# A change to a kernel

A Trainium2 kernel in raw Bass. Each change is traced through the code before it is run; then its result is given, and at the end why.

## The inputs

From the reference program:

~~~python
D_MODEL = 1024
BATCH = 1
SEQ = 1024
DEPTH = 1
D_MIX = D_MODEL
D_REC = D_MIX // 2
N_REC_BLOCKS = 8
REC_BLOCK = D_REC // N_REC_BLOCKS
CONV_WIDTH = 4
RGLRU_C = 8.0
D_ATT = D_MIX - D_REC
HEAD_DIM = 64
N_HEADS = D_ATT // HEAD_DIM
Q_BLOCK = 128
D_IN_PROJ = 2 * D_REC + 3 * D_ATT + N_HEADS
N_EXPERTS = 32
TOP_K = 4
D_EXPERT = D_MODEL
SWIGLU_LIMIT = 7.0
SWIGLU_ALPHA = 1.702
EXPERT_BLOCK = 128
EPS = 1e-6
kernel_name = "hybrid_rglru_fox_moe_layer"
_drawn_inputs = setup_inputs
def setup_inputs(seed: int = 0) -> dict:
    key = jax.random.key(seed)
    ks = jax.random.split(key, 24)
    f32 = jnp.float32
    L = DEPTH
    def nrm(k, shape, scale):
        return jax.random.normal(k, shape, f32) * scale
    a0 = jax.random.uniform(ks[9], (L, D_REC), f32, 0.9, 0.999)
    sig = a0 ** (1.0 / RGLRU_C)
    rg_lambda = jnp.log(sig) - jnp.log1p(-sig)
    return {
        "x": nrm(ks[0], (BATCH, SEQ, D_MODEL), 1.0),
        "ln1_w": 1.0 + nrm(ks[1], (L, D_MODEL), 0.02),
        "w_in": nrm(ks[2], (L, D_MODEL, D_IN_PROJ), D_MODEL ** -0.5),
        "conv_w": nrm(ks[3], (L, CONV_WIDTH, D_REC), CONV_WIDTH ** -0.5),
        "conv_b": nrm(ks[4], (L, D_REC), 0.02),
        "w_rg_a": nrm(ks[5], (L, N_REC_BLOCKS, REC_BLOCK, REC_BLOCK), REC_BLOCK ** -0.5),
        "b_rg_a": nrm(ks[6], (L, D_REC), 0.02),
        "w_rg_i": nrm(ks[7], (L, N_REC_BLOCKS, REC_BLOCK, REC_BLOCK), REC_BLOCK ** -0.5),
        "b_rg_i": nrm(ks[8], (L, D_REC), 0.02),
        "rg_lambda": rg_lambda,
        "b_forget": jax.random.uniform(ks[10], (L, N_HEADS), f32, 1.0, 4.0),
        "q_norm_w": 1.0 + nrm(ks[11], (L, HEAD_DIM), 0.02),
        "k_norm_w": 1.0 + nrm(ks[12], (L, HEAD_DIM), 0.02),
        "rec_out_norm_w": 1.0 + nrm(ks[13], (L, D_REC), 0.02),
        "attn_out_norm_w": 1.0 + nrm(ks[14], (L, D_ATT), 0.02),
        "w_out": nrm(ks[15], (L, D_MIX, D_MODEL), D_MIX ** -0.5),
        "ln2_w": 1.0 + nrm(ks[16], (L, D_MODEL), 0.02),
        "w_router": nrm(ks[17], (L, D_MODEL, N_EXPERTS), D_MODEL ** -0.5),
        "b_router": nrm(ks[18], (L, N_EXPERTS), 0.01),
        "w_gate_up": nrm(ks[19], (L, N_EXPERTS, D_MODEL, 2 * D_EXPERT), D_MODEL ** -0.5),
        "b_gate_up": nrm(ks[20], (L, N_EXPERTS, 2 * D_EXPERT), 0.02),
        "w_down": nrm(ks[21], (L, N_EXPERTS, D_EXPERT, D_MODEL), D_EXPERT ** -0.5),
        "b_down": nrm(ks[22], (L, N_EXPERTS, D_MODEL), 0.02),
    }
def setup_inputs(seed=0):
    import zlib
    import numpy as np
    out = dict(_drawn_inputs(seed))
    spreads = {}
    factors = {'b_rg_a': 4.714,
     'b_rg_i': 4.983,
     'q_norm_w': 2.759,
     'k_norm_w': 2.759,
     'b_gate_up': 6.825,
     'b_down': 7.832}
    for name, (base, spread) in spreads.items():
        noise = np.random.default_rng([zlib.crc32(name.encode()), seed]).standard_normal(out[name].shape)
        drawn = base * np.exp(spread * noise) if base else spread * noise
        out[name] = __import__('jax').numpy.asarray(drawn.astype(out[name].dtype))
    for name, factor in factors.items():
        out[name] = (out[name] * factor).astype(out[name].dtype)
    return out
~~~

## The kernel

This version passes the check below. Parts that the changes do not touch are left out, as marked.

~~~python
from contextlib import ExitStack
import concourse.bass as bass
from concourse import mybir
P = 128
D = 1024
S = 1024
T = S // P
KT = D // P
DR = 512
CT = DR // P
H, HD = 8, 64
TAPS = 4
E_, TOPK = 32, 4
CHUNK = 256
NB = CHUNK // P
# ... lines 16 to 20 left out
ITEMS = E_ + TOPK * S // CHUNK
# ... lines 22 to 27 left out
AX = mybir.AxisListType
# ... lines 29 to 33 left out
        self.eng, self.sem, self.n = eng, sem, 0
# ... lines 35 to 38 left out
def stage_a(nc, m, a):
    with ExitStack() as ctx:
        def at(name, shape, dt, off):
            return nc.alloc_sbuf_tensor_at("A_" + name, shape, dt, offset=m.base + off)
        def sem(name):
            m.done_sems.append(nc.alloc_semaphore(name="A_" + name))
            return m.done_sems[-1]
        def psum(name, shape):
            return ctx.enter_context(nc.psum_tensor("A_" + name, shape, F32))
# ... lines 48 to 52 left out
        w_hi = [at(f"w_hi{i}", [P, KT, P], F32R, o + 4 * KIB * (3 + i)) for i in range(2)]
# ... lines 54 to 131 left out
        block = ctx.enter_context(nc.Block())
# ... lines 133 to 192 left out
        def _(act):
            step = Chain(act, act_step)
            def split_hi(n):
                act.wait_ge(w_in_s[n % 3], 16 * (n // 3 + 1))
                if n < 16:
                    if n >= 2:
                        act.wait_ge(proj_s, n - 1)
                    act.activation(w_hi[n % 2][:], w_st[n % 3][:], ACT.Copy).then_inc(whi_s, 1)
# ... lines 201 to 234 left out
            def recur(c):
# ... lines 236 to 240 left out
                for b in range(2):
                    r, o_ = slice(b * HD, (b + 1) * HD), (b + 1) % 2 * HD
# ... lines 243 to 323 left out
        def _(dve):
            step = Chain(dve, dve_step)
            def split_lo(n):
                dve.wait_ge(whi_s, n + 1)
                hi = w_hi[n % 2][:] if n < 16 else v_hi[:, :, (n - 16) * P:(n - 15) * P]
                lo = w_lo[n % 2][:] if n < 16 else v_lo[:, :, (n - 16) * P:(n - 15) * P]
                dve.tensor_tensor(lo, w_st[n % 3][:], f32(hi), ALU.subtract).then_inc(wlo_s, 1)
# ... lines 331 to 352 left out
            def h_part(g):
                half, k = g // KT, g % KT
                dve.wait_ge(h_hi_s, g + 1)
                dve.scalar_tensor_tensor(out=h_lo[:, k, half * 512:(half + 1) * 512], in0=p_g[g % 2][:, g // 2 % 2, :],
                                         scalar=ln1[:, k:k + 1], in1=f32(h_hi[:, k, half * 512:(half + 1) * 512]),
                                         op0=ALU.mult, op1=ALU.subtract).then_inc(h_lo_s, 1)
# ... lines 359 to 408 left out
            for n in range(16):
# ... lines 410 to 435 left out
                elif n == 10:
                    log1p_exp(T * H, 2)
                    dve.tensor_tensor(m.logf[:], z, zlog, ALU.subtract).then_inc(logf_s, 1)
# ... lines 439 to 466 left out
            dve.tensor_tensor(rs[:], rs[:], rs_b[0:NR, :], ALU.subtract).then_inc(rest_s, 1)
            dve.wait_ge(mid_s, 1)
            dve.tensor_tensor(rs_b[64:64 + NR, :], rs[:], rs_b[32:32 + NR, :], ALU.subtract).then_inc(rest_s, 1)
            dve.wait_ge(c_hi_s, 1)
            dve.tensor_tensor(c_row[:], c_row[:], m.c_b[0:H, :], ALU.subtract).then_inc(c_rest, 1)
            dve.wait_ge(c_mid_s, 1)
            step(dve.tensor_tensor(m.c_b[64:64 + H, :], c_row[:], m.c_b[32:32 + H, :], ALU.subtract))
# ... lines 474 to 476 left out
        def _(pe):
            def three(out, hi, lo, xhi, xlo, first, last):
                pe.matmul(out, hi, xhi, start=first, stop=False)
                pe.matmul(out, hi, xlo, start=False, stop=False)
                return pe.matmul(out, lo, xhi, start=False, stop=last)
# ... lines 482 to 495 left out
            def project(n, half, k):
                r = slice(half * 512, (half + 1) * 512)
                return three(p_in[n % 2][:, half, :], w_hi[n % 2][:, k, :], w_lo[n % 2][:, k, :],
# ... lines 499 to 535 left out
            def gates(c):
# ... lines 537 to 542 left out
                for half in range(2):
                    for g, w in enumerate((wa, wi)):
                        for b in range(2):
                            r, o_ = slice(b * HD, (b + 1) * HD), (b + g) % 2 * HD
# ... lines 547 to 574 left out
            for n in range(2, 16):
                project_all(n)
                if n <= 8 and n % 2 == 0:
                    gates(n // 2 - 1)
# ... lines 579 to 591 left out
            for t in range(T):
                if t >= 4:
                    pe.wait_ge(v_act, t - 3)
                for k in range(KT):
                    r = slice(t * P, (t + 1) * P)
# ... lines 597 to 604 left out
def stage_b(nc, m, a):
    with ExitStack() as ctx:
        def at(name, shape, dt, off):
            return nc.alloc_sbuf_tensor_at("B_" + name, shape, dt, offset=m.base + off)
        def sem(name):
            return ctx.enter_context(nc.semaphore("B_" + name))
# ... lines 611 to 620 left out
        p_s = [ctx.enter_context(nc.psum_tensor(f"B_p_s{i}", [P, S], F32)) for i in range(2)]
        p_t = ctx.enter_context(nc.psum_tensor("B_p_t", [P, S], F32))
        p_o = [ctx.enter_context(nc.psum_tensor(f"B_p_o{i}", [P, DR], F32)) for i in range(2)]
# ... lines 624 to 644 left out
        def rows_of(q, side):
            i = blocks[q][side]
            return slice(i * P, (i + 1) * P)
        def out_at(side):
            return 2 * P * side
        def home_of(n):
            return p_o[1] if n % 4 >= 2 else p_t
# ... lines 652 to 655 left out
        def spread_home(h):
            if h < 2:
                return [p_s[h][:, 0:512], p_s[h][:, 512:S]]
            return [p_t[:, 0:512], p_t[:, 512:S]] if h % 2 == 0 else [p_o[0][:], p_o[1][:]]
        block = ctx.enter_context(nc.Block())
# ... lines 661 to 669 left out
        def _(pe):
# ... lines 671 to 680 left out
            def score_pair(n):
# ... lines 682 to 688 left out
                for c0 in range(0, L, 512):
                    c1 = min(c0 + 512, L)
                    for e in range(2):
                        r = slice(e * HD, (e + 1) * HD)
# ... lines 693 to 828 left out
        def _(dve):
# ... lines 830 to 835 left out
            def subtract(n):
# ... lines 837 to 846 left out
                dve.tensor_tensor_reduce(out=tile_of(n)[:, 0:L], in0=p_s[n % 2][:, 0:L], in1=c_key[:, h, 0:L],
                                         scale=1.0, scalar=-3.0e38, op0=ALU.subtract, op1=ALU.max,
# ... lines 849 to 876 left out
            subtract(0)
            subtract(1)
            key_rows(4)
            subtract(2)
            subtract(3)
# ... lines 882 to 884 left out
            for u in range(NU):
                n = 4 * u
                inverse(n + 2)
                if u + 1 < NU:
                    subtract(n + 4)
                    subtract(n + 5)
# ... lines 891 to 893 left out
                if u + 1 < NU:
                    subtract(n + 6)
                    subtract(n + 7)
# ... lines 897 to 902 left out
                if u % 2 and u // 2 < KT - 2:
                    k = u // 2
                    dve.wait_ge(wo_hi_s, k + 1)
                    dve.tensor_tensor(m.wo_lo[:, k, :], wo_raw[:, k, :], f32(m.wo_hi[:, k, :]),
                                      ALU.subtract).then_inc(wo_lo_s, 1)
# ... lines 908 to 911 left out
def stage_c(nc, m, a):
    with ExitStack() as ctx:
        def at(name, shape, dt, off):
            return nc.alloc_sbuf_tensor_at("C_" + name, shape, dt, offset=m.base + off)
        def sem(name):
            return ctx.enter_context(nc.semaphore("C_" + name))
# ... lines 918 to 931 left out
        p_m = [ctx.enter_context(nc.psum_tensor(f"C_p_m{i}", [P, 512], F32)) for i in range(2)]
        p_o = [ctx.enter_context(nc.psum_tensor(f"C_p_o{i}", [P, D], F32)) for i in range(2)]
        p_l = [ctx.enter_context(nc.psum_tensor(f"C_p_l{i}", [P, E_], F32)) for i in range(2)]
# ... lines 935 to 943 left out
        block = ctx.enter_context(nc.Block())
# ... lines 945 to 969 left out
        def _(pool):
            step = Chain(pool, pool_step)
            pool.wait_ge(mix_lo_s, CT)
            for ap, pattern, base, mult in ((m.iota_e, [[1, E_]], 0, 0), (m.iota_lo, [[1, P], [0, GROUP]], 0, 0),
                                            (m.iota_hi, [[1, NB * (ITEMS + 1)], [0, GROUP]], 0, 0),
                                            (m.row_no, [[P, T], [0, TOPK]], 1, 1),
                                            (m.spare, [[0, ITEMS + 1], [P, NB]], S, 1), (m.item_no, [[0, 1]], 0, 1),
                                            (m.limit, [[-FINE, NV + 1]], WIDTHS[1] + FINE, 0),
                                            (m.fulls, [[CHUNK, S // CHUNK]], CHUNK, 0)):
# ... lines 979 to 984 left out
            step(pool.memset(m.limit[:, 0:1], float(CHUNK)))
# ... lines 986 to 990 left out
        def _(act):
# ... lines 992 to 1000 left out
            for g in range(2 * CT):
                c, half = g % CT, g // CT
                r = slice(half * 512, (half + 1) * 512)
# ... lines 1004 to 1022 left out
        def _(dve):
            step = Chain(dve, dve_step)
            for c in range(CT):
                dve.wait_ge(mix_hi_s, c + 1)
                dve.tensor_tensor(mix_lo[:, c, :], m.rec[:, c, :], f32(mix_hi[:, c, :]), ALU.subtract).then_inc(mix_lo_s, 1)
            for half in range(2):
                r = slice(half * 512, (half + 1) * 512)
# ... lines 1030 to 1033 left out
                if half == 0:
                    for i in range(2):
                        k = KT - 2 + i
                        dve.wait_ge(wo_hi_s, i + 1)
                        dve.tensor_tensor(m.wo_lo[:, k, :], wo_raw[:, k, :], f32(m.wo_hi[:, k, :]),
                                          ALU.subtract).then_inc(wo_lo_s, 1)
                for c in range(CT):
                    dve.wait_ge(mix_hi_s, CT + 4 * half + c + 1)
                    dve.tensor_tensor(mix_lo[:, CT + c, r], m.att[:, c, r], f32(mix_hi[:, CT + c, r]),
                                      ALU.subtract).then_inc(mix_lo_s, 1)
            dve.wait_ge(in_s, 48)
            def logits(t):
# ... lines 1046 to 1048 left out
                q = slice(TOPK * t, TOPK * (t + 1))
# ... lines 1050 to 1054 left out
                step(dve.tensor_reduce(m.chosen_b[:, t, :], m.picked[:, q, :].rearrange("p k e -> p e k"), AX.X, ALU.max))
# ... lines 1056 to 1075 left out
        def _(pe):
            def part(t, ks):
                r = slice(t * P, (t + 1) * P)
                for half in range(2):
                    w = slice(half * 512, (half + 1) * 512)
# ... lines 1081 to 1141 left out
def stage_d(nc, m, a):
    NI = ITEMS + 1
    SLOTB = NB * NI
# ... lines 1145 to 1149 left out
    with ExitStack() as ctx:
# ... lines 1151 to 1163 left out
        def sem(name):
            return ctx.enter_context(nc.semaphore("D_" + name))
        ex, esum = at("ex", [P, T, TOPK], F32), at("esum", [P, T], F32)
        cnt, full, rem = (at(n, [P, E_], F32) for n in ("cnt", "full", "rem"))
        four = at("four", [P, S // CHUNK, E_], F32)
# ... lines 1169 to 1186 left out
        p_pos = ctx.enter_context(nc.psum_tensor("D_p_pos", [P, T, E_], F32))
        p_cnt = ctx.enter_context(nc.psum_tensor("D_p_cnt", [P, E_], F32))
        p_row = ctx.enter_context(nc.psum_tensor("D_p_row", [P, SLOTB], F32))
        p_gate = ctx.enter_context(nc.psum_tensor("D_p_gate", [P, 2, SLOTB], F32))
        p_b = ctx.enter_context(nc.psum_tensor("D_p_b", [P, 32, E_], F32))
        p_eid = ctx.enter_context(nc.psum_tensor("D_p_eid", [P, P], F32))
        p_warm = ctx.enter_context(nc.psum_tensor("D_p_warm", [P, 4 * P], F32))
# ... lines 1194 to 1196 left out
        bias_in, bias_mm, bias_s = sem("bias_in"), sem("bias_mm"), sem("bias_s")
        eid_s, eid_mm, items_s = sem("eid_s"), sem("eid_mm"), sem("items_s")
        rows_in_s, zeroed, idx_s = sem("rows_in_s"), sem("zeroed"), sem("idx_s")
        block = ctx.enter_context(nc.Block())
        @block.sync
        def _(sp):
# ... lines 1203 to 1205 left out
            e = sp.value_load(m.items[0:1, 0:1], min_val=0, max_val=E_ - 1)
# ... lines 1207 to 1209 left out
        def _(pool):
# ... lines 1211 to 1214 left out
            pool.tensor_copy(m.first_idx[:], m.rows_in[:, 0:NB]).then_inc(idx_s, 1)
            pool.wait_ge(idx_s, 1)
            for b in range(NB):
                pool.indirect_dma_start(m.first_rows[:, b, :], None, m.h2_d,
                                        bass.IndirectOffsetOnAxis(ap=m.first_idx[:, b:b + 1], axis=0),
                                        bounds_check=token_max, oob_is_err=False).then_inc(m.gathered, 16)
        @block.scalar
        def _(act):
# ... lines 1223 to 1225 left out
            act.activation(m.bias[:], p_b[:, 0:24, :].rearrange("p j e -> p e j"), ACT.Copy).then_inc(bias_s, 1)
        @block.vector
        def _(dve):
            step = Chain(dve, dve_step)
            dve.tensor_tensor(ex[:], m.top8[:, :, 0:TOPK], m.top8[:, :, 0:1].to_broadcast([P, T, TOPK]),
                              ALU.subtract).then_inc(gap_s, 1)
            dve.wait_ge(pos_mm, 1)
            step(dve.tensor_copy(cnt[:], p_cnt[:]))
            step(dve.tensor_tensor(four[:], cnt[:].unsqueeze(1).to_broadcast([P, S // CHUNK, E_]),
                                   m.fulls[:].unsqueeze(2).to_broadcast([P, S // CHUNK, E_]), ALU.is_ge))
            step(dve.tensor_reduce(full[:], four[:].rearrange("p q e -> p e q"), AX.X, ALU.add))
            step(dve.scalar_tensor_tensor(out=rem[:], in0=full[:], scalar=-float(CHUNK), in1=cnt[:],
# ... lines 1238 to 1240 left out
            step(dve.tensor_tensor(kind[:], over[:, 1:NV + 1, :], over[:, 0:NV, :], ALU.subtract))
# ... lines 1242 to 1248 left out
            step(dve.tensor_reduce(eid[:], over[:, 0:NV, :].rearrange("p v e -> p (v e)"), AX.X, ALU.add))
# ... lines 1250 to 1252 left out
            step(dve.tensor_scalar(full_rows[:], full[:], float(CHUNK), None, ALU.mult))
            step(dve.tensor_tensor(start[:], upto[:], share[:], ALU.subtract))
            step(dve.tensor_scalar(base_full[:], start[:, 0, :], float(CHUNK), None, ALU.mult))
            step(dve.tensor_tensor(start[:, 0, :], start[:, 0, :], full[:], ALU.add))
            step(dve.tensor_tensor(start[:], start[:], kind[:], ALU.mult))
            step(dve.tensor_reduce(jump[:], start[:].rearrange("p v e -> p e v"), AX.X, ALU.add))
            step(dve.scalar_tensor_tensor(out=jump[:], in0=jump[:], scalar=float(CHUNK), in1=base_full[:],
                                          op0=ALU.mult, op1=ALU.subtract))
            step(dve.tensor_tensor(jump[:], jump[:], full_rows[:], ALU.subtract))
# ... lines 1262 to 1271 left out
            step(dve.tensor_reduce(dest[:], slot_of[:], AX.X, ALU.add))
# ... lines 1273 to 1282 left out
            for g in range(0, NG, BATCH):
                at_g = slice(g, g + BATCH)
# ... lines 1285 to 1289 left out
            step(dve.tensor_reduce(esum[:], ex[:], AX.X, ALU.add))
# ... lines 1291 to 1299 left out
            step(dve.tensor_tensor(ex_lo[:], ex_q, ex_hi[:], ALU.subtract))
            for g in range(0, NG, BATCH):
                at_g = slice(g, g + BATCH)
# ... lines 1303 to 1312 left out
            step(dve.scalar_tensor_tensor(out=m.gates[:], in0=p_gate[:, 0, :], scalar=1.0 / UP, in1=low_part[:],
# ... lines 1314 to 1352 left out
def stage_e(nc, m, a, fast):
    SW, SX = (2.0 ** 8, 2.0 ** 4) if fast else (1.0, 2.0 ** 12)
    S1 = SW * SX
# ... lines 1356 to 1358 left out
    tag = "E" if fast else "G"
    NC = 12
    NG = 8
    CW = 256
    RI = 4
    RING = 6
    NP = 4
    FREE = 2
# ... lines 1367 to 1370 left out
    with ExitStack() as ctx:
        def at(name, shape, dt, off):
            return nc.alloc_sbuf_tensor_at(tag + "_" + name, shape, dt, offset=m.base + off)
        def sem(name):
            return ctx.enter_context(nc.semaphore(tag + "_" + name))
        w_st = m.w_st if fast else [at(f"w_st{i}", [P, KT, 2 * CW], F32, 16 * KIB * i) for i in range(NSLOT)]
        o = 16 * NSLOT
        if fast:
            hi_at, lo_at = [o + 4 * i for i in range(RI)] + [180, 184], [o + 4 * (RI + i) for i in range(RI)] + [194, 198]
            w_hi = [at(f"w_hi{i}", [P, KT, CW], F16, hi_at[i] * KIB) for i in range(RING)]
            w_lo = [at(f"w_lo{i}", [P, KT, CW], F16, lo_at[i] * KIB) for i in range(RING)]
        o += 8 * RI
        if fast:
            x_hi, x_lo = (at(n, [P, KT, CHUNK], F16, (o + 4 * i) * KIB) for i, n in enumerate(("x_hi", "x_lo")))
        else:
            x_f = at("x_f", [P, KT, CHUNK], F32, o * KIB)
        o += 8
        a_f = at("a_f", [P, KT, CHUNK], F32, o * KIB)
        if fast:
            a_hi, a_lo = (at(n, [P, KT, CHUNK], F16, (o + 4 * i) * KIB) for i, n in enumerate(("a_hi", "a_lo")))
        rows = at("rows", [P, NB, D], F32, 144 * KIB)
        y_t = at("y_t", [P, KT, CHUNK], F32, 152 * KIB)
        y_rows = at("y_rows", [P, NB, D], F32, 160 * KIB)
        gate, sig, up = ([at(f"{n}{i}", [P, 2, CHUNK], F32, (168 + 4 * q + 2 * i) * KIB) for i in range(2)]
                         for q, n in enumerate(("gate", "sig", "up")))
        bias = at("bias", [P, 24], F32, 202 * KIB)
        gates = at("gates", [P, NB], F32, 202 * KIB + 128)
        idx_in = at("idx_in", [P, NB], U32, 202 * KIB + 192)
        idx_out = at("idx_out", [P, NB], U32, 202 * KIB + 256)
        total, total_all, peak, peak_min = (at(n, [P, NC], F32, 203 * KIB + 64 * i)
                                            for i, n in enumerate(("total", "total_all", "peak", "peak_min")))
        warm = at("warm", [P, 1], F32, 202 * KIB + 704)
        out_of = at("out_of", [P, 4], F32, 202 * KIB + 512)
        ln2 = at("ln2", [P, KT], F32, 202 * KIB + 576)
        ln2_peak = at("ln2_peak", [P, 1], F32, 202 * KIB + 640)
        p_g, p_u, p_d, p_t = ([ctx.enter_context(nc.psum_tensor(f"{tag}_{n}{i}", [P, 2, 256], F32)) for i in range(2)]
                              for n in ("p_g", "p_u", "p_d", "p_t"))
        w_in = m.w_in if fast else [sem(f"w_in{i}") for i in range(NSLOT)]
        hi_s, lo_s, gu_mm, d_mm = sem("hi_s"), sem("lo_s"), sem("gu_mm"), sem("d_mm")
# ... lines 1410 to 1416 stand in the diff
        peak_s, fold_s, ln2_in, judge_s, bad_s, bad_mm = (sem(n) for n in (
            "peak_s", "fold_s", "ln2_in", "judge_s", "bad_s", "bad_mm"))
        x_out_s = x_lo_s if fast else x_hi_s
        down_hi_s, down_lo_s, down_peak_s, act_s, act_hi_s = (sem(n) for n in (
            "down_hi_s", "down_lo_s", "down_peak_s", "act_s", "act_hi_s"))
        def staged(c):
            return w_st[slot(c)][:, :, part(c) * CW:(part(c) + 1) * CW]
        def blocks(w):
            return -(-w // P)
        def x_step(w):
            return NP // (2 * blocks(w))
        def x_bank(g, first):
            return p_d[g - 2] if first and g >= 2 else p_t[g % 2]
        def halves(w):
            return fast and w >= HALVES
# ... lines 1432 to 1434 left out
        def border(eng, v):
            return eng.value_load(m.bounds[0:1, v:v + 1], min_val=0, max_val=ITEMS - 1)
        def early_borders(eng):
            return [border(eng, v) for v in range(EARLY)] if fast else []
        def by_class(eng, n_items, early, body):
            if not fast:
                with eng.Fori(0, n_items) as i:
                    body(i, CHUNK)
# ... lines 1443 to 1459 left out
        def expert(eng, i):
            return eng.value_load(m.items[0:1, bass.ds(i, 1)], min_val=0, max_val=E_ - 1)
        def count(eng):
            return eng.value_load((m.n_items if fast else m.n_redo)[0:1, 0:1], min_val=1 if fast else 0, max_val=ITEMS - 1)
        def if_any(eng, n_items, body):
            if fast:
                body()
            else:
                with eng.If(n_items > 0):
                    body()
        block = ctx.enter_context(nc.Block())
        @block.sync
        def _(sp):
            def load(e, q):
                sp.dma_start(w_st[q][:], weights_of(a, e, q)).then_inc(w_in[q], 16)
            if fast:
# ... lines 1476 to 1479 left out
            n_items = count(sp)
            def run():
                if fast:
# ... lines 1483 to 1502 left out
                def load_down(i, e_next):
                    sp.wait_ge(down_lo_s, NP * i + 2)
                    load(e_next, 4)
                    sp.wait_ge(down_lo_s, NP * i + 4)
                    load(e_next, 5)
                if fast:
                    n_wide = sp.value_load(m.n_wide[0:1, 0:1], min_val=0, max_val=ITEMS - 1)
# ... lines 1510 to 1516 left out
                    with sp.If(n_items - 1 > n_wide):
                        with sp.Fori(n_wide, n_items - 1) as i:
# ... lines 1519 to 1523 left out
                else:
                    with sp.Fori(0, n_items - 1) as i:
# ... lines 1526 to 1529 left out
                        sp.wait_ge(d_mm, NP * i + 2)
                        load(e_next, 4)
                        sp.wait_ge(d_mm, NP * i + 4)
                        load(e_next, 5)
                once, ahead = sp.snap(16 * n_items), sp.snap(16 * n_items + 16)
                for q in range(NSLOT):
                    sp.wait_ge(w_in[q], ahead if fast and q < 2 else once)
                sp.sem_inc(gone_s, 1)
            if_any(sp, n_items, run)
        @block.gpsimd
        def _(pool):
            def gather(i, k):
                pool.tensor_copy(idx_in[:], m.rows_in[:, bass.ds(i * NB, NB)]).then_inc(idx_s, 1)
                pool.wait_ge(idx_s, k)
                pool.sem_inc(gone_s, 1)
                for b in range(NB):
                    pool.indirect_dma_start(rows[:, b, :], None, m.h2_d, bass.IndirectOffsetOnAxis(ap=idx_in[:, b:b + 1], axis=0),
                                            bounds_check=token_max, oob_is_err=False).then_inc(gathered, 16)
            token_max = pool.to_reg(S - 1)
            def send(i):
                pool.wait_ge(y_rows_s, FREE + NP * i + 2)
                pool.sem_inc(gone_s, 1)
                for b in range(NB):
                    pool.indirect_dma_start(a.out[0], bass.IndirectOffsetOnAxis(ap=idx_out[:, b:b + 1], axis=0),
                                            y_rows[:, b, :], None, bounds_check=token_max, oob_is_err=False,
                                            compute_op=ALU.add).then_inc(scattered, 16)
            n_items = count(pool)
# ... lines 1557 to 1562 stand in the diff
                    pool.sem_inc(cleared, 1)
                    pool.sem_inc(idx_s, 1)
                    pool.sem_inc(gone_s, 1)
                else:
                    pool.memset(rows[:], 0.0).then_inc(cleared, 1)
                    pool.wait_ge(cleared, 1)
                    gather(0, 1)
                pool.iota(idx_out[:], pattern=[[P, NB]], base=S, channel_multiplier=1).then_inc(cleared, 1)
                pool.wait_ge(cleared, 2)
                pool.memset(warm[:], 0.0).then_inc(warm_s, 1)
                pool.wait_ge(warm_s, 1)
                pool.memset(gates[:], 0.0).then_inc(gates_s, 1)
                pool.wait_ge(gates_s, 1)
                pool.memset(y_t[:], 0.0).then_inc(yt_s, FREE)
                pool.wait_ge(yt_s, FREE)
                pool.memset(y_rows[:], 0.0).then_inc(y_rows_s, FREE)
                pool.wait_ge(y_rows_s, FREE)
                pool.sem_inc(gate_s, FREE)
                pool.sem_inc(up_s, FREE)
                pool.wait_ge(x_mm, NP)
                pool.wait_ge(gathered, 16 * NB)
                gather(1, 2)
                def body(i, w):
                    send(i)
                    pool.tensor_copy(gates[:], m.gates[:, bass.ds(i * NB, NB)]).then_inc(gates_s, 1)
                    pool.wait_ge(x_mm, NP * (i + 2))
                    pool.wait_ge(gathered, 16 * NB * (i + 2))
                    gather(i + 2, 2 * i + 3)
                    pool.wait_ge(scattered, 16 * NB * (i + 1))
                    pool.tensor_copy(idx_out[:], m.rows_out[:, bass.ds(i * NB, NB)]).then_inc(idx_s, 1)
                    pool.wait_ge(idx_s, 2 * i + 4)
# ... lines 1594 to 1602 stand in the diff
                act.activation(w_hi[r][:], staged(c), ACT.Copy, scale=SW).then_inc(hi_s if c < NG else down_hi_s, 1)
            def x_part(i, g, w, first=False):
                act.wait_ge(x_mm, NP * i + x_step(w) * (g + 1))
                k0, b = 4 * (g % 2), g // 2
                n = min(w - b * P, P)
                act.activation((x_hi if fast else x_f)[:, k0:k0 + 4, b * P:b * P + n],
                               x_bank(g, first)[:].rearrange("p a (b n) -> p (a b) n", n=P)[:, :, 0:n], ACT.Copy, scale=SX
                               ).then_inc(x_hi_s, x_step(w))
            def y_part(i, j, nb):
                act.wait_ge(y_mm, NP * i + (j + 2) % NP + 1)
                if j == 0:
                    act.wait_ge(scattered, 16 * NB * (i + 1))
                act.wait_ge(gates_s, i + (2 if j < 2 else 1))
                for b in range(nb):
                    ins = act.activation(y_rows[:, b, j * CW:(j + 1) * CW], p_t[j % 2][:, b, :], ACT.Copy,
                                         scale=gates[:, b:b + 1])
                ins.then_inc(y_rows_s, 1)
            any_items = None if fast else count(act)
            def run():
                if fast:
                    act.wait_ge(w_in[slot(0)], 16)
                    split_hi(0, 0)
                for g in range(NP):
                    x_part(0, g, CHUNK, True)
                if fast:
# ... lines 1628 to 1630 left out
                n_items = count(act)
                early = early_borders(act)
                def body(i, w):
                    def sigmoid(j):
                        act.wait_ge(gate_s, FREE + NP * i + j + 1)
                        act.activation(sig[j % 2][:, :, 0:w], gate[j % 2][:, :, 0:w], ACT.Sigmoid, scale=ALPHA / S1
                                       ).then_inc(sig_s, 1)
                    def y_bias(j):
                        if j == 0:
                            act.wait_ge(bias_s, i + 1)
                        act.wait_ge(d_mm, NP * i + j + 1)
                        if fast and not halves(w) and j % 2 == 1:
                            act.sem_inc(down_lo_s, 2)
# ... lines 1644 to 1648 left out
                    def activated_hi(j):
                        act.wait_ge(act_s, NP * i + j + 1)
# ... lines 1651 to 1657 left out
                    for c in range(NG):
# ... lines 1659 to 1667 left out
                        else:
                            act.wait_ge(gu_mm, NG * i + c + 1)
                            if fast:
# ... lines 1671 to 1673 left out
                        if c < 2:
                            y_part(i, 2 + c, NB)
# ... lines 1676 to 1680 left out
                    for g in range(2, 2 * blocks(w)):
                        x_part(i + 1, g, w)
                    y_bias(0)
                    if halves(w):
                        act.wait_ge(gu_mm, NG * i + NG)
                        next_hi(1)
                    y_bias(1)
                    if halves(w):
                        next_hi(2)
                    y_bias(2)
                    y_part(i, 0, blocks(w))
                    if halves(w):
                        next_hi(3)
# ... lines 1694 to 1707 stand in the diff
                    largest()
                dve.scalar_tensor_tensor(out=w_lo[r][:], in0=staged(c), scalar=SW, in1=w_hi[r][:],
                                         op0=ALU.mult, op1=ALU.subtract,
                                         accum_out=total[:, c:c + 1]).then_inc(lo_s if c < NG else down_lo_s, 1)
                if not first:
                    largest()
            def fold(k, wide):
                dve.wait_ge(fold_s, 2 * k)
                dve.wait_ge(peak_s, NG * k)
                dve.wait_ge(down_peak_s, NP * (k + 1) if wide else NP)
                dve.tensor_tensor(total_all[:], total_all[:], total[:], ALU.add).then_inc(fold_s, 1)
                dve.tensor_tensor(peak_min[:], peak_min[:], peak[:], ALU.min).then_inc(fold_s, 1)
            def x_part(i, g, w, first=False):
# ... lines 1721 to 1732 stand in the diff
                if fast:
                    dve.memset(total_all[:], 0.0).then_inc(fold_s, 1)
                    dve.memset(peak_min[:], 1.0).then_inc(fold_s, 1)
                    dve.memset(total[:, NG:NC], 0.0).then_inc(down_peak_s, 2)
                    dve.memset(peak[:, NG:NC], 1.0).then_inc(down_peak_s, 2)
                    split_lo(1, 0, 0, True)
                    for g in range(NP):
                        x_part(0, g, CHUNK, True)
                    for c in range(1, RI):
                        split_lo(c + 1, c, c, True)
                def body(i, w):
                    e = expert(dve, i)
                    dve.wait_ge(yt_s, FREE + NP * i)
# ... lines 1746 to 1748 left out
                    dve.tensor_copy(bias[:, 16:24], of_expert[:, 16:24]).then_inc(bias_s, 1)
                    def clip_gate(j):
                        if j == 0:
                            dve.wait_ge(bias_s, i + 1)
# ... lines 1753 to 1757 left out
                    def gate_times_sig(j):
                        dve.wait_ge(sig_s, NP * i + j + 1)
# ... lines 1760 to 1768 left out
                    def product(j):
                        dve.wait_ge(prod_s, NP * i + j + 1)
                        dve.wait_ge(up_s, FREE + NP * i + j + 1)
                        if j == 0:
                            dve.wait_ge(d_mm, NP * i)
# ... lines 1774 to 1777 left out
                    def activated_lo(j):
                        dve.wait_ge(act_hi_s, NP * i + j + 1)
                        dve.scalar_tensor_tensor(out=a_lo[:, 2 * j:2 * j + 2, 0:w], in0=up[j % 2][:, :, 0:w],
                                                 scalar=SA / S1 / S1, in1=a_hi[:, 2 * j:2 * j + 2, 0:w],
                                                 op0=ALU.mult, op1=ALU.subtract).then_inc(a_s, 1)
                    for c in range(NG):
# ... lines 1784 to 1789 left out
                        if halves(w):
                            cc = c + RI
                            split_lo(NG * i + cc + 1 if cc < NG else NP * i + cc - NG + 1, cc, ring(cc, w))
                            if c % 2 == 1:
                                activated_lo(j)
                        elif fast:
# ... lines 1796 to 1799 left out
                        if c % 2 == 0:
                            gate_times_sig(j)
                    if halves(w):
                        fold(i + 1, True)
                        dve.wait_ge(fold_s, 2 * (i + 2))
                    if halves(w):
                        x_part(i + 1, 0, w)
                        x_part(i + 1, 1, w)
                        split_lo(NG * (i + 1) + 1, 0, 0, True)
                        x_part(i + 1, 2, w)
                        x_part(i + 1, 3, w)
                        for c in range(1, RI):
                            split_lo(NG * (i + 1) + c + 1, c, c, True)
                    elif fast:
# ... lines 1814 to 1819 stand in the diff
                        dve.wait_ge(judge_s, k)
                    dve.wait_ge(fold_s, 2 * (n_items + 1))
                    dve.wait_ge(ln2_in, 16)
                    judge(dve.tensor_scalar(total_all[:], total_all[:], 0.0, 0.0, ALU.mult, ALU.is_equal), 1)
                    judge(dve.tensor_reduce(out_of[:, 1:2], peak_min[:], AX.X, ALU.min), 2)
                    judge(dve.tensor_reduce(ln2_peak[:], ln2[:], AX.X, ALU.max, apply_absolute_value=True), 3)
                    judge(dve.tensor_scalar(out_of[:, 2:3], ln2_peak[:], LN_HIGH, None, ALU.is_gt), 4)
                    judge(dve.tensor_scalar(out_of[:, 3:4], ln2_peak[:], LN_LOW, None, ALU.is_lt), 5)
                    judge(dve.tensor_reduce(out_of[:, 0:1], total_all[:], AX.X, ALU.add), 6)
# ... lines 1829 to 1834 stand in the diff
            if_any(dve, n_items, run)
        @block.tensor
        def _(pe):
            def turn_rows(i, g, w, free=None):
                if g == 0:
                    pe.wait_ge(gathered, 16 * NB * (i + 1))
                if free:
                    free()
                bank = x_bank(g, free is None)
                for q in range(4):
                    k = 4 * (g % 2) + q
                    ins = pe.transpose(bank[:, q // 2, (q % 2) * P:(q % 2 + 1) * P],
                                       rows[:, g // 2, k * P:(k + 1) * P], m.ident[:])
                ins.then_inc(x_mm, x_step(w))
            def turn_y(i, j, w):
                nb = blocks(w)
                if j < 2:
                    pe.wait_ge(yt_s, FREE + NP * i + j + 1)
                    pe.wait_ge(x_out_s, NP * (i + 1) + x_step(w) * (2 * nb - 1 + j))
                else:
                    pe.wait_ge(yt_s, FREE + NP * i + j - 3)
                    pe.wait_ge(y_rows_s, FREE + NP * i + j - 3)
                for b in range(nb):
                    for h in range(2):
                        ins = pe.transpose(p_t[j % 2][:, b, h * P:(h + 1) * P],
                                           y_t[:, 2 * j + h, b * P:(b + 1) * P], m.ident[:])
# ... lines 1861 to 1870 stand in the diff
                                  m.ident_b[:].unsqueeze(1).to_broadcast([P, 4, P]), start=True, stop=True)
                def body(i, w):
                    def split_chunk(c, banks, hi, lo, k0=0, k1=KT):
                        for h in range(2):
                            for k in range(k0, k1):
                                o_ = banks[:, h, 0:w]
                                wh = w_hi[ring(c, w)][:, k, h * P:(h + 1) * P]
                                wl = w_lo[ring(c, w)][:, k, h * P:(h + 1) * P]
                                pe.matmul(o_, wh, hi[:, k, 0:w], start=h == 0 and k == 0, stop=False,
                                          skip_group_check=True)
                                pe.matmul(o_, wh, lo[:, k, 0:w], start=False, stop=False, skip_group_check=True)
                                ins = pe.matmul(o_, wl, hi[:, k, 0:w], start=False, stop=k == KT - 1,
                                                skip_group_check=True)
                        if k1 == KT:
                            ins.then_inc(gu_mm if c < NG else d_mm, 1)
                    def whole_chunk(c, banks, x, k0=0, k1=KT):
                        for h in range(2):
                            for k in range(k0, k1):
# ... lines 1889 to 1892 left out
                    pe.wait_ge(x_out_s, NP * (i + 1))
                    for c in range(NG):
                        j = c // 2
                        pe.wait_ge(gate_s if c % 2 == 0 else up_s, NP * i + j + 1)
                        banks = (p_g if c % 2 == 0 else p_u)[j % 2]
                        if fast:
                            pe.wait_ge(lo_s, NG * i + c + 1)
                            split_chunk(c, banks, x_hi, x_lo)
# ... lines 1901 to 1903 left out
                        if c < 2:
                            turn_y(i, 2 + c, CHUNK)
                    for g in range(2):
                        turn_rows(i + 1, g, w, lambda: pe.wait_ge(y_rows_s, FREE + NP * i + 1 + g))
                    def down(j, k0=0, k1=KT):
                        if halves(w):
                            split_chunk(NG + j, p_d[j % 2], a_hi, a_lo, k0, k1)
                        else:
                            whole_chunk(NG + j, p_d[j % 2], a_f, k0, k1)
                    def down_lo_sy(j):
                        if halves(w):
                            pe.wait_ge(down_lo_s, NP * i + j + 1)
                        else:
                            pe.wait_ge(w_in[slot(NG + j)], 16 * (i + 1))
                        pe.wait_ge(yt_s, NP * i + j + 1)
                    down_lo_sy(0)
                    pe.wait_ge(a_s, NP * i + 3)
# ... lines 1921 to 1923 left out
                    pe.wait_ge(a_s, NP * i + 4)
                    down(0, 6, KT)
                    for g in range(2, 2 * blocks(w)):
                        turn_rows(i + 1, g, w, lambda: pe.wait_ge(x_out_s, NP * (i + 1) + g - 1))
                    down(1, 6, KT)
                    for j in range(2, NP):
# ... lines 1930 to 1932 left out
                by_class(pe, n_items, early, body)
                turn_y(n_items, 2, CHUNK)
                turn_y(n_items, 3, CHUNK)
                if fast:
# ... lines 1937 to 1941 left out
def build(nc, a, stages="ABCDEF"):
# ... lines 1943 to 1965 left out
    NI = ITEMS + 1
    o = 188 * KIB
    m.bias = at("bias", [P, E_, 24], F32, o)
    m.rows_in = at("rows_in", [P, NB * NI], U32, o + 3 * KIB)
    m.rows_out = at("rows_out", [P, NB * NI], U32, o + 3 * KIB + 512)
    m.gates = at("gates", [P, NB * NI], F32, o + 4 * KIB)
    m.items = at("items", [1, NI + 1], I32, o + 4 * KIB + 512)
    m.bounds = at("bounds", [1, NV], I32, o + 5 * KIB)
    m.n_items = m.bounds[:, NV - 1:NV]
# ... lines 1975 to 1989 left out
    m.iota_lo, m.iota_hi = table("iota_lo", [P, P, GROUP], F16), table("iota_hi", [P, NB * NI, GROUP], F16)
    m.row_no = table("row_no", [P, T * TOPK], F16)
    m.spare = table("spare", [P, NI, NB], F32)
    m.item_no, m.limit = table("item_no", [P, 1], F32), table("limit", [P, NV + 1], F32)
    m.fulls = table("fulls", [P, S // CHUNK], F32)
# ... lines 1995 to 1997 left out
    m.first_rows = at("first_rows", [P, NB, D], F32, 144 * KIB)
    m.first_idx = at("first_idx", [P, NB], U32, 202 * KIB + 192)
    o = 204 * KIB
    m.row_sum = at("row_sum", [P, T * H], F32, o + 2304)
    m.c_b = at("c_b", [3 * 32, S], BF16, 188 * KIB)
    m.sel = at("sel", [3 * 32, H], BF16, o + 2880)
    if "A" in stages:
        stage_a(nc, m, a)
        nc.clear_and_free_semaphores(m.done_sems)
        with nc.Block():
            pass
    if "B" in stages:
        stage_b(nc, m, a)
    if "C" in stages:
        stage_c(nc, m, a)
    with ExitStack() as ctx:
# ... lines 2014 to 2019 stand in the diff
            stage_e(nc, m, a, True)
            stage_e(nc, m, a, False)
    return m
_INS = ["x", "ln1_w", "w_in", "conv_w", "conv_b", "w_rg_a", "b_rg_a", "w_rg_i", "b_rg_i", "rg_lambda", "b_forget",
        "q_norm_w", "k_norm_w", "rec_out_norm_w", "attn_out_norm_w", "w_out", "ln2_w", "w_router", "b_router",
        "w_gate_up", "b_gate_up", "w_down", "b_down"]
def kernel(**inputs):
    import numpy as np
    import concourse.bacc as bacc
    from concourse.bass_utils import run_bass_kernel_spmd
    nc = bacc.Bacc("TRN2", target_bir_lowering=False, num_devices=1)
    arrays, args = {}, Memory()
    for name in _INS:
# ... lines 2033 to 2039 left out
~~~

## The check

Each version is built for the chip and then run in the instruction-level simulator with its race detector on. The run must end, and the outputs must be finite and agree with the reference within bounds. A version can fail by a data race, a semaphore race, a deadlock, NaN or inf, wrong values, a read of memory that it has not written, or a refusal by the build. The simulator fills memory that was never written with NaN and refuses most reads of bytes that still belong to an earlier tile.

## Change 1, to the kernel above

~~~diff
--- before.py
+++ after.py
@@ -1410,7 +1410,7 @@
         gate_s, up_s, yt_s, y_rows_s = sem("gate_s"), sem("up_s"), sem("yt_s"), sem("y_rows_s")
         sig_s, prod_s, a_s = sem("sig_s"), sem("prod_s"), sem("a_s")
         x_mm, x_hi_s, x_lo_s, y_mm = sem("x_mm"), sem("x_hi_s"), sem("x_lo_s"), sem("y_mm")
-        gathered, scattered = m.gathered if fast else sem("gathered"), sem("scattered")
+        gathered, scattered = (m.gathered, m.scattered) if fast else (sem("gathered"), sem("scattered"))
         bias_s, gates_s, idx_s = sem("bias_s"), sem("gates_s"), sem("idx_s")
         restored = sem("restored")
         cleared, gone_s, warm_s = sem("cleared"), sem("gone_s"), sem("warm_s")
@@ -1557,6 +1557,8 @@
             early = early_borders(pool)
             def run():
                 if not fast:
+                    pool.wait_ge(m.scattered, 16 * NB * (n_sent + 1))
+                    pool.sem_inc(gone_s, 1)
                     pool.dma_start(a.out[0], m.x2_d).then_inc(restored, 16)
                     pool.wait_ge(restored, 16)
                 if fast:
@@ -1594,9 +1596,15 @@
                 by_class(pool, n_items, early, body)
                 send(n_items)
                 pool.wait_ge(gathered, 16 * NB * (n_items + 2))
-                pool.wait_ge(scattered, 16 * NB * (n_items + 1))
+                if not fast:
+                    pool.wait_ge(scattered, 16 * NB * (n_items + 1))
                 pool.sem_inc(gone_s, 1)
+            if not fast:
+                n_sent = pool.value_load(m.n_items[0:1, 0:1], min_val=1, max_val=ITEMS - 1)
             if_any(pool, n_items, run)
+            if not fast:
+                pool.wait_ge(m.scattered, 16 * NB * (n_sent + 1))
+                pool.sem_inc(gone_s, 1)
         @block.scalar
         def _(act):
             def split_hi(c, r):
@@ -1694,14 +1702,12 @@
                     y_bias(3)
                     y_part(i, 1, blocks(w))
                 by_class(act, n_items, early, body)
-                y_part(n_items, 2, NB)
-                y_part(n_items, 3, NB)
             if_any(act, any_items, run)
         @block.vector
         def _(dve):
             def split_lo(k, c, r, first=False):
                 def largest():
-                    dve.tensor_reduce(peak[:, c:c + 1], w_hi[r][:, :, 0:8], AX.XY, ALU.max,
+                    dve.tensor_reduce(peak[:, c:c + 1], w_hi[r][:, :, 0:1], AX.XY, ALU.max,
                                       apply_absolute_value=True).then_inc(peak_s if c < NG else down_peak_s, 1)
                 dve.wait_ge(hi_s if c < NG else down_hi_s, k)
                 if first:
@@ -1721,12 +1727,10 @@
                 dve.wait_ge(x_hi_s, NP * i + x_step(w) * (g + 1))
                 b = g // 2
                 n = min(w - b * P, P)
-                for h in range(2):
-                    q = 4 * (g % 2) + 2 * h
-                    r = (slice(None), slice(q, q + 2), slice(b * P, b * P + n))
-                    ins = dve.scalar_tensor_tensor(out=x_lo[r], in0=x_bank(g, first)[:, h, :].rearrange("p (b n) -> p b n", n=P)[:, :, 0:n],
-                                                   scalar=SX, in1=x_hi[r], op0=ALU.mult, op1=ALU.subtract)
-                ins.then_inc(x_lo_s, x_step(w))
+                k0 = 4 * (g % 2)
+                r = (slice(None), slice(k0, k0 + 4), slice(b * P, b * P + n))
+                dve.scalar_tensor_tensor(out=x_lo[r], in0=x_bank(g, first)[:].rearrange("p a (b n) -> p (a b) n", n=P)[:, :, 0:n],
+                                         scalar=SX, in1=x_hi[r], op0=ALU.mult, op1=ALU.subtract).then_inc(x_lo_s, x_step(w))
             n_items = count(dve)
             early = early_borders(dve)
             def run():
@@ -1814,6 +1818,16 @@
                         for g in range(2 * blocks(w)):
                             x_part(i + 1, g, w)
                 by_class(dve, n_items, early, body)
+                def last_rows(j):
+                    dve.wait_ge(y_mm, NP * n_items + j - 1)
+                    dve.wait_ge(gates_s, n_items + 1)
+                    for b in range(NB):
+                        ins = dve.tensor_scalar(y_rows[:, b, j * CW:(j + 1) * CW], p_t[j % 2][:, b, :], gates[:, b:b + 1],
+                                                None, ALU.mult)
+                    ins.then_inc(y_rows_s, 1)
+                if not fast:
+                    last_rows(2)
+                    last_rows(3)
                 if fast:
                     def judge(ins, k):
                         ins.then_inc(judge_s, 1)
@@ -1829,6 +1843,8 @@
                     judge(dve.tensor_scalar(out_of[:, 0:1], out_of[:, 0:1], NC - 0.5, None, ALU.is_lt), 7)
                     judge(dve.tensor_scalar(out_of[:, 1:2], out_of[:, 1:2], LOW, None, ALU.is_lt), 8)
                     dve.tensor_reduce(ln2_peak[:], out_of[:], AX.X, ALU.add).then_inc(bad_s, 1)
+                    last_rows(2)
+                    last_rows(3)
                     dve.wait_ge(bad_mm, 1)
                     judge(dve.tensor_scalar(ln2_peak[0:1, :], p_g[0][0:1, 0, 0:1], 0.5, None, ALU.is_gt), 9)
                     judge(dve.tensor_tensor(m.n_redo[:], ln2_peak[0:1, :], m.n_items[:], ALU.mult), 10)
@@ -1861,10 +1877,12 @@
                 ins.then_inc(y_mm, 1)
             any_items = None if fast else count(pe)
             def run():
-                for g in range(NP):
-                    turn_rows(0, g, CHUNK)
+                turn_rows(0, 0, CHUNK)
+                turn_rows(0, 1, CHUNK)
                 n_items = count(pe)
                 early = early_borders(pe)
+                turn_rows(0, 2, CHUNK)
+                turn_rows(0, 3, CHUNK)
                 if fast:
                     for _ in range(4):
                         pe.matmul(p_u[1][:].rearrange("p a n -> p (a n)"), m.ident_b[:],
@@ -2014,6 +2032,7 @@
         m.w_st = [at(f"E_w_st{q}", [P, KT, 512], F32, 16 * KIB * q) for q in range(NSLOT)]
         m.w_in = [ctx.enter_context(nc.semaphore(f"E_w_in{q}")) for q in range(NSLOT)]
         m.gathered = ctx.enter_context(nc.semaphore("E_gathered"))
+        m.scattered = ctx.enter_context(nc.semaphore("E_scattered"))
         if "D" in stages:
             stage_d(nc, m, a)
         if "E" in stages:
~~~

### Trace

1. Hunks in order.
 - a: `scattered` becomes `m.scattered` in the fast stage; the redo keeps its own semaphore.
 - b: the redo's pool waits on `m.scattered` before restoring `a.out[0]`.
 - c: the fast pool drops its last wait on `scattered`; the redo loads `n_sent` and waits again after `if_any`.
 - d: act loses `y_part(n_items, 2, NB)` and `y_part(n_items, 3, NB)`.
 - e: `peak` is taken over `0:1` of `w_hi` instead of `0:8`.
 - f: DVE `x_part` becomes one instruction over four k.
 - g: DVE gains `last_rows(2)` and `last_rows(3)`, which read `p_t`, write `y_rows` and increment `y_rows_s`, in both stages.
 - h: PE puts two `turn_rows` after its value loads.
 - i: `m.scattered` is allocated in the outer context.

2. Hunks a, b, c, i. Sends run for i = 0 to n_items, each with NB = 2 DMAs of 16, so the total is 32*(n+1), which is `16 * NB * (n_sent + 1)` with `n_sent` read from the same `m.n_items`. `n_sent` is assigned before `if_any` calls `run`. Can the redo overwrite bytes that a late scatter still reads? `y_rows` (160 KiB) and `idx_out` are first written by the redo's pool, after `pool.wait_ge(m.scattered, ...)`. Its act writes to `y_rows` come behind `gates_s` increments that the pool makes later. The restore of `a.out[0]` also follows that wait. With no redo items, the wait after `if_any` covers the output. The semaphore lives in the outer stack, so closing the fast stage does not free it. This closes.

3. Hunk e. `peak` stays [P,1]; the reduction is over [P, 8, 1]. The maximum can only be smaller, so `peak_min < LOW` can only be truer. LOW is not printed. A true judgement leads to the full-precision redo, not to wrong output. Closed as to values.

4. Hunk f. `x_bank` is [P,2,256]; `p a (b n) -> p (a b) n` with n = 128 gives [P,4,128], step 128 and contiguous, so it merges. Transposes write `bank[:, q // 2, (q % 2) * P:...]`, hence index q matches k0 + q. Act already writes `x_hi` through the same view. One PSUM input and one SBUF input is legal on DVE. `x_step(w)` is still incremented once per g. Closed.

5. Hunk h. PE still issues `turn_rows` 0, 1, 2, 3; only register loads come between. Closed.

6. Hunk g, waits of the data. `last_rows(2)` waits `y_mm >= 4n + 1` and `last_rows(3)` `y_mm >= 4n + 2`. The removed `y_part` waited NP*i + (j+2)%NP + 1, which is 4n+1 and 4n+2. `gates_s >= n+1` is unchanged. `p_t[j % 2]` is PSUM, `gates[:, b:b+1]` is a pointer scalar in SBUF, and y_rows is F32 in SBUF: legal on DVE. The previous scatter of `y_rows`: act's `y_part(n-1, 0)` waits `scattered >= 32n` and then increments `y_rows_s`; PE `turn_y(n, 2)` waits for that increment; DVE waits for `y_mm`. That chain closes.

7. Hunk g, the increments of `y_rows_s`. Until now act alone made them after the pool's first FREE = 2. Trip n-1 on act: y_part 2 and 3 bring FREE+4(n-1)+1 and +2, then `y_part(i, 0, ...)` brings FREE+4n-1, and after `y_bias(3)`, `y_part(i, 1, ...)` brings FREE+4n. For n = 1: the values are 3, 4, 5, 6.
 PE then runs `turn_y(n_items, 2, CHUNK)`, whose wait is `pe.wait_ge(y_rows_s, FREE + NP * i + j - 3)`, FREE+4n-1, or 5 for n = 1. It needs `y_part(n-1, 0)` only. Its `yt_s` wait, FREE+4n-1, needs y_bias up to j = 2.
 `turn_y(n_items, 3, CHUNK)` waits `y_rows_s >= FREE + 4n`, or 6, which stood for `y_part(n-1, 1)` having read `p_t[1]`.

8. Question: can DVE's `last_rows(2)` increment come before act's increment of `y_part(n-1, 1)`? Act's `y_part(n-1, 1)` waits `y_mm >= 4n`, reached at `turn_y(n-1, 1)`, before `turn_y(n, 2)` on PE. PE does not wait for that read before `turn_y(n, 2)`. `turn_y(n, 2)` raises `y_mm` to 4n+1, and DVE is free to run `last_rows(2)` while act is still in `y_bias(3)` or `y_part(n-1, 1)`. DVE's increment then moves `y_rows_s` from 5 to 6, and PE's wait for 6 passes without act's increment.

9. Question: does another wait order act's last increment ahead of DVE's? On DVE, `x_part` waits `x_hi_s`, which act raises before its y_bias and y_part. `gates_s >= n+1` comes from the pool's `gates` copy in body n-1, after `send(n-1)`, which waits `y_rows_s >= FREE+4(n-1)+2`: too early. In the fast stage `fold_s`, `ln2_in` and `judge_s` concern DVE and a load. On PE, `yt_s >= FREE+4n` in `turn_y(n,3)` needs `y_bias(3)`, still before `y_part(n-1, 1)` on act. The loops are each engine's own `Fori`, with no barrier printed. Formerly act's own program order put `y_part(n, 2)` behind `y_part(n-1, 1)`; moving it to DVE removed that.

10. Consequence. PE's transpose for j = 3 writes `p_t[1]`, one 2 KiB bank, possibly while act reads it for `y_part(n-1, 1)`. The Trainium skill's PSUM page says that a TensorE write and a ScalarE read in the same bank and quadrant collide and are not arbitrated. The root is that one wait can be met by increments of two engines that nothing orders. `send(n)`, waiting for FREE+4n+2, still needs all increments and is sound.

11. Deadlock check. Fast DVE does `last_rows` after `bad_s` and before `bad_mm`. PE issues both `turn_y` before its fast tail. `last_rows(2)` needs `turn_y(n,2)`, and `last_rows(3)` `turn_y(n,3)`, and both need the pool's `gates_s >= n+1`; the count of `turn_y(n,3)` is reached. No cycle. In the redo no judge stands before them, so DVE is even freer to be early.

12. Weighing. Hunks a to c, e, f, h and i hold. The fault is in g: unordered increments of `y_rows_s` from act and DVE, against PE's wait for FREE+4n. A detector that reasons about order flags that wait whatever the timing; the bank overlap on `p_t[1]` follows from it and depends on the schedule. Forecast: a semaphore race on `y_rows_s`, with a pass left only if act's read is ordered in a way not printed.

Verdict before the run: it fails with a semaphore race (chance of passing: 24 in 100).

### Result

The version failed with a semaphore race.

~~~text
SemaphoreRace: PE (I-19529) waits for semaphore $185 E_y_rows_s >= 130, which can be met by Activation (I-8865) (incremented it to 130) and also by DVE (I-11468) (incremented it to 131): on hardware the wait may pass after either.
~~~

## Trying a fix

Steps 7 to 9 found this fault. With n_items = 32, FREE + NP * 32 = 130, the wait of `turn_y(n_items, 3, CHUNK)`. Activation's 130 is `y_part(31, 1)`; DVE's 131 belongs to `last_rows`. DVE must wait for 130 before its own increments.

~~~diff
--- before.py
+++ after.py
@@ -1820,4 +1820,5 @@
                 by_class(dve, n_items, early, body)
                 def last_rows(j):
+                    dve.wait_ge(y_rows_s, FREE + NP * n_items)
                     dve.wait_ge(y_mm, NP * n_items + j - 1)
                     dve.wait_ge(gates_s, n_items + 1)
~~~

Pool and Activation make the first FREE + NP * n_items increments, so both DVE increments now follow every one that PE's wait counts, in the fast stage and in the redo. Activation's last `y_part` needs `turn_y(n_items - 1, 1)` and the pool's gates, neither of which waits for `last_rows`, so no cycle appears. The final `send` still sees its full count. The remaining risk is a second fault in the longer-lived `m.scattered` or the redo's extra wait. Chance of passing: 85 in 100.

The patched version passed the check.

The run confirms that the added wait on `y_rows_s` removes the race; the patched version was not run on a chip. The place of `turn_y(n_items - 1, 1)`, on which the argument against a cycle rests, is on left-out lines; the passing run showed no deadlock. It cures the fault and keeps all of the change. `last_rows(2)` gives up its possible overlap with act's last `y_part`, though it reads only `p_t[0]`; a wait before its last `tensor_scalar` alone would leave the first one free. For `last_rows(3)` the wait is already met.

## Why change 1 failed

An increment that a wait for at least a count does not count is safe when it is ordered after the wait, or after the increments that the wait counts. DVE's increment to 131 was ordered after neither; the patch puts it after those that the wait counts. Before the change, act's program order protected the wait. A chip could be harmed: PE could write `p_t[1]` while act reads it. That overlap is not run.

The trace in hindsight. Steps 8 and 9 decided it, and they hold: DVE's `last_rows(2)` is not held behind act's `y_part(n-1, 1)`. Step 7's `yt_s` reading and the place of `turn_y(n-1, 1)` in step 8 rested on left-out lines. The result settles step 9's doubt whether some wait orders act first: the checker found none. Step 10's bank overlap is possible but not named by the message; the patched version excludes it, since PE's wait again implies act's last increment.

To carry over. When work moves to another engine but keeps its semaphore, check every wait for at least a count on that semaphore: an increment that the wait does not count is safe when it is ordered after the wait or after the increments that it counts. A wait for that count before the new engine's first increment is one way to order them.
